# A change to a kernel

A Trainium2 kernel in raw Bass. Each change is traced through the code before it is run; then its result is given, and at the end why.

## The inputs

From the reference program:

~~~python
D_MODEL = 1024
BATCH = 1
SEQ = 256
DEPTH = 1
DEC_BATCH = 1
DEC_SEQ = 1024
PAST_LEN = 128
H_RET = 4
DK_RET = 128
DV_RET = 128
RET_CHUNK = 128
H_HG = 4
DK_HG = 128
DV_HG = 128
HG_CHUNK = 64
N_EXPERTS = 16
CAPACITY_FACTOR = 2
D_EXPERT = 2048
ROPE_BASE = 10000.0
NORM_EPS = 1e-6
RET_QK = H_RET * DK_RET
RET_V = H_RET * DV_RET
HG_K = H_HG * DK_HG
HG_V = H_HG * DV_HG
COL_SIZES = [RET_QK, RET_QK, RET_V, RET_V, HG_K, HG_V, HG_K, HG_K, HG_V, D_MODEL, D_MODEL]
D_IN = int(sum(COL_SIZES))
kernel_name = "hybrid_bidir_retention_hgrn2_ec_moe"
_drawn_inputs = setup_inputs
def setup_inputs(seed: int = 0) -> dict:
    key = jax.random.key(seed)
    ks = jax.random.split(key, 24)
    nrm = lambda k, shape, scale: jax.random.normal(k, shape, jnp.float32) * scale
    gain = lambda k, shape: 1.0 + 0.01 * jax.random.normal(k, shape, jnp.float32)
    L, D = DEPTH, D_MODEL
    return {
        "x_prompt": nrm(ks[0], (BATCH, SEQ, D), 1.0),
        "x_sample": nrm(ks[1], (DEC_BATCH, DEC_SEQ, D), 1.0),
        "c_prompt": nrm(ks[2], (BATCH, D), 1.0),
        "c_sample": nrm(ks[3], (DEC_BATCH, D), 1.0),
        "w_ada": nrm(ks[4], (L, D, 6 * D), 0.5 * D ** -0.5),
        "b_ada": nrm(ks[5], (L, 6 * D), 0.01),
        "g_pre1": gain(ks[6], (L, D)),
        "g_post1": gain(ks[7], (L, D)),
        "w_in": nrm(ks[8], (L, D, D_IN), D ** -0.5),
        "gn_ret": gain(ks[9], (L, RET_V)),
        "gn_hg": gain(ks[10], (L, HG_V)),
        "lb_logits": nrm(ks[11], (L + 1, HG_K), 0.5),
        "w_br_ret": nrm(ks[12], (L, RET_V, D), RET_V ** -0.5),
        "w_br_hg": nrm(ks[13], (L, HG_V, D), HG_V ** -0.5),
        "w_out": nrm(ks[14], (L, D, D), D ** -0.5),
        "g_pre2": gain(ks[15], (L, D)),
        "g_post2": gain(ks[16], (L, D)),
        "w_router": nrm(ks[17], (L, D, N_EXPERTS), D ** -0.5),
        "w_gate": nrm(ks[18], (L, N_EXPERTS, D, D_EXPERT), D ** -0.5),
        "w_up": nrm(ks[19], (L, N_EXPERTS, D, D_EXPERT), D ** -0.5),
        "w_down": nrm(ks[20], (L, N_EXPERTS, D_EXPERT, D), D_EXPERT ** -0.5),
    }
def setup_inputs(seed=0):
    import zlib
    import numpy as np
    out = dict(_drawn_inputs(seed))
    spreads = {}
    factors = {'g_pre1': 2.843,
     'g_post1': 3.163,
     'gn_ret': 6.272,
     'gn_hg': 5.029,
     'g_pre2': 2.682,
     'g_post2': 8.0}
    for name, (base, spread) in spreads.items():
        noise = np.random.default_rng([zlib.crc32(name.encode()), seed]).standard_normal(out[name].shape)
        drawn = base * np.exp(spread * noise) if base else spread * noise
        out[name] = __import__('jax').numpy.asarray(drawn.astype(out[name].dtype))
    for name, factor in factors.items():
        out[name] = (out[name] * factor).astype(out[name].dtype)
    return out
~~~

## The kernel

This version passes the check below. Parts that the changes do not touch are left out, as marked.

~~~python
from contextlib import ExitStack
import numpy as np
# ... lines 3 to 8 stand in the diff
ACT = mybir.ActivationFunctionType
AX_X = mybir.AxisListType.X
P = 128
D = 1024
KC = D // P
SEQS = (256, 1024)
NTOK = sum(SEQS)
NT = NTOK // P
TILE_GROUP = [0 if t < SEQS[0] // P else 1 for t in range(NT)]
FIRST_TILE = [TILE_GROUP.index(g) for g in range(2)]
LAST_TILE = [NT - 1 - TILE_GROUP[::-1].index(g) for g in range(2)]
HEADS = 4
NCOLG = 9
# ... lines 22 to 27 stand in the diff
CAPS = tuple(2 * s // NE for s in SEQS)
CAPT = sum(CAPS)
BLKS = [(0, 512), (512, 512), (1024, 256)]
TGRP = [(0, 4), (4, 4), (8, 2)]
def shape_constants():
# ... lines 33 to 39 left out
    ret = np.zeros((HEADS, P, 388), f)
    for h in range(HEADS):
# ... lines 42 to 63 left out
def phase_modulation(nc, t):
    with ExitStack() as ctx:
        sb = lambda n, s, d=F32: ctx.enter_context(nc.sbuf_tensor(n, s, d))
        sem = lambda n: ctx.enter_context(nc.semaphore("m_" + n))
# ... lines 68 to 71 left out
        NW = 4
# ... lines 73 to 94 left out
        s_w = [sem(f"w{i}") for i in range(NW)]
        s_x = [sem(f"x{i}") for i in range(NX)]
        s_csilu, s_mod, s_modsb, s_col = sem("csilu"), sem("mod"), sem("modsb"), sem("col")
        s_cols, s_ss, s_var, s_rstd, s_xn = sem("cols"), sem("ss"), sem("var"), sem("rstd"), sem("xn")
        s_xt, s_xact, s_xdve = sem("xt"), sem("xact"), sem("xdve")
# ... lines 100 to 102 left out
        w_in = t.w_in[0][:, 0:NCOLG * HEADS * P].rearrange("(c p) (g h x) -> c p h g x", p=P, g=NCOLG, h=HEADS)
# ... lines 104 to 106 left out
        def evacuate(eng, u):
# ... lines 108 to 110 left out
            for c in range(4):
# ... lines 112 to 114 left out
                if u % 2 == 0:
                    ins = eng.activation(dst, src, ACT.Identity, scale=a, bias=b)
                else:
                    ins = eng.tensor_scalar(dst, src, a, b, ALU.mult, ALU.add)
            ins.then_inc(s_xact if u % 2 == 0 else s_xdve, 1)
        block = ctx.enter_context(nc.Block())
        @block.sync
        def _(sp):
# ... lines 123 to 166 left out
        def _(pe):
# ... lines 168 to 204 left out
        def _(act):
            act.wait_ge(s_c, 32)
            act.activation(c_silu[:], c_raw[:], ACT.Silu).then_inc(s_csilu, 1)
            act.wait_ge(s_lb, 1)
            act.activation(lb_low[:], lb_diff[:], ACT.Sigmoid).then_inc(s_lb, 1)
            for j in range(NJ):
                i = (j - SQUARES) // 2
                if (j - SQUARES) % 2 == 0 and 0 <= i < NX:
                    act.wait_ge(s_x[i], 16)
                    for tl in (2 * i, 2 * i + 1):
                        act.drain()
                        act.activation(square[:, 0:D], x_sb[:, tl], ACT.Square,
                                       accum_out=ssum[:, tl:tl + 1]).then_inc(s_ss, 1)
                i = (j - NORM) // 2
                if (j - NORM) % 2 == 0 and 0 <= i < NX:
                    act.wait_ge(s_var, i + 1)
                    act.activation(ssum[:, 2 * i:2 * i + 2], ssum[:, 2 * i:2 * i + 2], ACT.Sqrt).then_inc(s_rstd, 1)
                if j == TURN:
                    act.wait_ge(s_cols, 1)
                if TURN <= j < TURN + NT:
                    evacuate(act, 2 * (j - TURN))
        @block.gpsimd
        def _(pool):
            for tl in range(1, NT, 2):
                pool.wait_ge(s_rstd, tl // 2 + 1)
                pool.tensor_scalar(x_sb[:, tl], x_sb[:, tl], ssum[:, tl:tl + 1], None, ALU.mult)
                pool.drain()
                pool.wait_ge(s_xn, tl)
                pool.sem_inc(s_xn, 1)
        @block.vector
        def _(dve):
# ... lines 236 to 241 left out
            def rows(j):
                dve.wait_ge(s_mod, j + 1)
                sl = columns_of(j)
# ... lines 245 to 290 left out
def phase_heads(nc, t):
    with ExitStack() as ctx:
        sb = lambda n, s, d=F32: ctx.enter_context(nc.sbuf_tensor(n, s, d))
        psum = lambda n: ctx.enter_context(nc.psum_tensor(n, [P, 512], F32))
        names = []
        def sem(n):
            names.append(ctx.enter_context(nc.semaphore("h_" + n)))
            return names[-1]
        w, rot, masks, leaves, ones = t.w_head, t.rot, t.masks, t.leaves, t.ones
        ret_c = sb("ret_c", [P, 388])
        cols = sb("cols", [P, 4])
# ... lines 302 to 333 left out
        s_store = ctx.enter_context(nc.semaphore("h_store"))
        s_a = sem("a")
        s_aact, s_advec = sem("aact"), sem("adve")
        s_sig = sem("sig")
# ... lines 338 to 344 left out
        s_t = sem("t")
# ... lines 346 to 348 left out
        s_prob, s_state, s_y, s_ycopy = sem("prob"), sem("state"), sem("y"), sem("ycopy")
        s_rec, s_sqrt, s_norm, s_out = sem("rec"), sem("sqrt"), sem("norm"), sem("out")
        s_yt = sem("yt")
        s_cols = sem("cols")
# ... lines 353 to 387 left out
        yT_dram = t.yT_dram
        def tiles(ap):
            return ap.rearrange("p (t x) -> p t x", x=P)
        with nc.Block() as block:
            @block.sync
            def _(sp):
                sp.sem_inc(s_store, 1)
        with nc.Fori(0, HEADS) as n:
            with nc.Block() as block:
                @block.sync
                def _(sp):
                    sp.dma_start(ret_c[:], t.c_ret[n]).then_inc(s_in, 16)
                    sp.wait_ge(s_a, len(units))
                    for c in range(KC):
                        sp.dma_start(w[:, c], w_next[c][:, n]).then_inc(s_next, 16)
                    for m in range(2):
                        sp.wait_ge(s_out, m + 1)
                        sp.dma_start(yT_dram[m, n], gated[:, 1 - m]).then_inc(s_store, 16)
                    sp.wait_ge(s_next, 16 * KC)
                @block.tensor
                def _(pe):
                    def project(u):
# ... lines 410 to 415 left out
                        bank = ps_a[u % 2]
# ... lines 417 to 446 left out
                    def item(i):
# ... lines 448 to 457 left out
                        for g in range(3):
# ... lines 459 to 461 left out
                            for x in range(m):
                                sl = slice((o + x) * P, (o + x + 1) * P)
# ... lines 464 to 492 left out
                    for g in range(3):
# ... lines 494 to 498 left out
                        for x in range(m):
                            sl = slice((o + x) * P, (o + x + 1) * P)
# ... lines 501 to 504 left out
                    def outputs(mixer, pr, values, qd, st):
                        for g in range(3):
# ... lines 507 to 509 left out
                            for x in range(m):
                                tl = o + x
                                sl = slice(tl * P, (tl + 1) * P)
# ... lines 513 to 535 left out
                def _(act):
# ... lines 537 to 592 left out
                    def ret_turned(tl):
                        u = tu("qk", tl)
                        act.wait_ge(s_t, u + 1)
                        sl = slice(tl * P, (tl + 1) * P)
# ... lines 597 to 638 left out
                def _(pool):
                    pool.wait_ge(s_cols, 1)
                    for d in range(2):
                        pool.wait_ge(s_ln, d + 1)
                        pool.tensor_scalar(logf[:, d, :, 1:129], logf[:, d, :, 1:129], LOG_FORGET_MIN, None,
                                           ALU.max).then_inc(s_lnc, 1)
                        pool.tensor_scalar(keyT[:, d], keyT[:, d], cols[:, 1:2], None, ALU.mult).then_inc(s_keys, 1)
                    for tl in range(NT):
                        pool.wait_ge(s_rm, tl + 1)
                        if tl >= 2:
                            pool.wait_ge(s_kd, 2 * (tl - 1))
                            pool.wait_ge(s_t, tu("qk", tl - 2) + 1)
                        mc, ms = (m12[:, tl % 2, k].rearrange("p (a h x) -> p a h x", a=2, h=2) for k in range(2))
                        o = qk[:, tl % 2].rearrange("p a (h x) -> p a h x", h=2)
                        pool.tensor_tensor(o[:, :, 0], mc[:, :, 0], ms[:, :, 1], ALU.subtract)
                        pool.tensor_tensor(o[:, :, 1], ms[:, :, 0], mc[:, :, 1], ALU.add).then_inc(s_rot, 1)
                @block.vector
                def _(dve):
# ... lines 657 to 704 left out
                    def mul(i):
# ... lines 706 to 720 left out
                        else:
                            m = LEVELS[kind]
                            o = halves(tiles(a), m)
                            first, second = (keyT[:, 0], qT[:]) if d == 0 else (qT[:], keyT[:, 1])
# ... lines 725 to 758 left out
                    def rotate(tl):
# ... lines 760 to 764 left out
                        for k in range(2):
                            ins = dve.tensor_tensor(m12[:, tl % 2, k].rearrange("p (a x) -> p a x", a=4),
# ... lines 767 to 784 left out
                    def chain(su0, st, decay):
                        for k in range(4):
# ... lines 787 to 789 left out
                            part = state_tiles[d][4 * (k % 2):4 * (k % 2) + 4]
# ... lines 791 to 807 left out
                    for g in range(3):
# ... lines 809 to 812 left out
                        dve.tensor_tensor(rprobs[:, o:o + m], src, ret_c[:, 0:P].unsqueeze(1).to_broadcast([P, m, P]),
                                          ALU.mult).then_inc(s_sfree, 1)
                    dve.drain()
                    dve.sem_inc(s_prob, 1)
# ... lines 817 to 837 left out
                    def normalise(mixer):
# ... lines 839 to 846 left out
                        dve.sem_inc(s_norm, 1)
# ... lines 848 to 850 left out
                    dve.wait_ge(s_sig, 1)
                    for mixer in range(2):
                        for g in range(3):
                            u = tu(f"y{mixer}", g)
                            o, m = BLKS[g]
                            dve.wait_ge(s_t, u + 1)
                            out = gated[:, 1 - mixer, o:o + m]
                            gain = cols[:, 3:4] if mixer == 0 else cols[:, 2:3]
                            dve.scalar_tensor_tensor(out=out, in0=ps_t[u % 2][:, 0:m], scalar=gain, in1=out,
                                                     op0=ALU.mult, op1=ALU.mult).then_inc(s_tdve, 1)
                        dve.drain()
                        dve.sem_inc(s_out, 1)
            with nc.Block() as block:
                @block.sync
                def _(sp):
                    for s in names:
                        sp.sem_clear(s)
        with nc.Block() as block:
# ... lines 869 to 949 stand in the diff
        @block.gpsimd
        def _(pool):
            pool.sem_inc(s_add, 2)
            with pool.Fori(0, KC // 2) as i:
                for u in range(UN):
                    o, m = BLKS[u % 3]
                    pool.wait_ge(s_part, i * UN + (u + 1))
                    pool.tensor_tensor(t.mergedT[:, i * 2 + u // 3, o:o + m], part[:, u % 2, 0, 0:m],
                                       part[:, u % 2, 1, 0:m], ALU.add).then_inc(s_add, 1)
def phase_residual(nc, t):
    with ExitStack() as ctx:
        sb = lambda n, s, d=F32: ctx.enter_context(nc.sbuf_tensor(n, s, d))
        sem = lambda n: ctx.enter_context(nc.semaphore("r_" + n))
        psum = lambda n: ctx.enter_context(nc.psum_tensor(n, [P, 512], F32))
# ... lines 964 to 990 left out
        block = ctx.enter_context(nc.Block())
        @block.sync
        def _(sp):
# ... lines 994 to 1007 left out
            sp.wait_ge(s["done"], 3)
# ... lines 1009 to 1015 left out
        def _(pool):
            pool.memset(zero[:], 0.0).then_inc(s["zero"], 1)
            for tl in range(NT):
                pool.wait_ge(s["scaled"], tl + 1)
                pool.wait_ge(s_x[tl % 3], 16 * (tl // 3 + 1))
                pool.tensor_tensor(x1[:, tl % 3], x1[:, tl % 3], x[:, tl % 3], ALU.add).then_inc(s["x1"], 1)
        @block.tensor
        def _(pe):
# ... lines 1024 to 1061 left out
            for g, (o, m) in enumerate(TGRP):
                bank = [ps_o[0][0], ps_o[0][1], ps_o[1][0]][g]
# ... lines 1064 to 1067 left out
        def _(act):
            def squares(tl):
                act.wait_ge(s["o"], tl + 1)
                for hf in range(2):
                    ins = act.activation(junk[:, hf * 512:(hf + 1) * 512], ps_o[tl % 2][hf][:], ACT.Square,
# ... lines 1073 to 1087 left out
            def modulate(tl):
# ... lines 1089 to 1092 left out
                for c in range(4):
                    ins = act.activation(h2T[:, tl % 2, c], ps_t[0][:, c * P:(c + 1) * P], ACT.Identity,
# ... lines 1095 to 1107 left out
        def _(dve):
# ... lines 1109 to 1117 left out
            def scaled(tl):
# ... lines 1119 to 1123 left out
                for hf in range(2):
                    sl = slice(hf * 512, (hf + 1) * 512)
                    ins = dve.scalar_tensor_tensor(out=x1[:, tl % 3, sl], in0=ps_o[tl % 2][hf][:],
# ... lines 1127 to 1129 left out
                dve.sem_inc(s["scaled"], 1)
            def modulate(tl):
# ... lines 1132 to 1135 left out
                for c in range(4):
                    ins = dve.tensor_scalar(h2T[:, tl % 2, 4 + c], ps_t[1][:, c * P:(c + 1) * P],
                                            t.scale2[:, 4 + c, g:g + 1], t.shift2[:, 4 + c, g:g + 1], ALU.mult, ALU.add)
                ins.then_inc(s["tv"], 1)
# ... lines 1140 to 1157 left out
            dve.tensor_tensor(lg[:], lp, mx[:].unsqueeze(2).to_broadcast([P, NT, NE]), ALU.subtract).then_inc(s["sm"], 1)
# ... lines 1159 to 1163 left out
            dve.tensor_tensor(lg[:], lg[:], mx[:].unsqueeze(2).to_broadcast([P, NT, NE]), ALU.mult).then_inc(s["aff"], 1)
            for g, (o, m) in enumerate(BLKS):
                bank = [ps_o[0][0], ps_o[0][1], ps_o[1][0]][g]
                dve.wait_ge(s["at"], g + 1)
                dve.tensor_copy(affT[:, o:o + m], bank[0:NE, 0:m]).then_inc(s["done"], 1)
# ... lines 1169 to 1172 left out
def phase_choice(nc, t):
    with ExitStack() as ctx:
        sb = lambda n, s, d=F32: ctx.enter_context(nc.sbuf_tensor(n, s, d))
        sem = lambda n: ctx.enter_context(nc.semaphore("c_" + n))
        CS, CP = CAPS[1], CAPS[0]
        HALF = SEQS[1] // 2
        R = 3 * NE
        aff = sb("aff", [R, HALF])
        best = sb("best", [R, CS])
        found = sb("found", [R, CS], U32)
        foundf = sb("foundf", [R, CS])
        flip = sb("flip", [P, P])
        cols = sb("cols_c", [P, 2, R])
        first = sb("first", [P, NE])
# ... lines 1187 to 1193 stand in the diff
            for h in range(2):
                o = SEQS[0] + h * HALF
                sp.dma_start(aff[h * NE:(h + 1) * NE], t.aff_dram[:, o:o + HALF]).then_inc(s_a, 16)
            sp.dma_start(aff[2 * NE:R, 0:SEQS[0]], t.aff_dram[:, 0:SEQS[0]]).then_inc(s_a, 16)
            sp.dma_start(flip[:], t.c_flip).then_inc(s_flip, 16)
            for j in range(4):
                expert_load(sp, t, t.ring, j, 0, j, t.s_ring[j])
        @block.vector
        def _(dve):
            dve.memset(aff[2 * NE:R, SEQS[0]:HALF], -1.0)
            dve.drain()
            dve.wait_ge(s_a, 48)
# ... lines 1206 to 1214 left out
            dve.sem_inc(s_f, 1)
            dve.wait_ge(s_t, 1)
            dve.tensor_copy(cols[:], ps[:, 0:2 * R].rearrange("p (k r) -> p k r", k=2)).then_inc(s_cols, 1)
# ... lines 1218 to 1221 left out
            dve.wait_ge(s_b, 1)
# ... lines 1223 to 1237 left out
        def _(pe):
            pe.wait_ge(s_f, 1)
            pe.transpose(ps[:, 0:R], best[:], t.ident[0:R, 0:R])
            pe.transpose(ps[:, R:2 * R], foundf[:], t.ident[0:R, 0:R]).then_inc(s_t, 1)
            pe.wait_ge(s_flip, 16)
            pe.wait_ge(s_cols, 1)
            for k in range(2):
                mm = pe.matmul(ps_b[:, k * NE:(k + 1) * NE], flip[:], cols[:, k, NE:2 * NE], start=True, stop=True)
            mm.then_inc(s_b, 1)
def phase_experts(nc, t):
# ... lines 1248 to 1250 left out
    with ExitStack() as ctx:
        sb = lambda n, s, d=F32: ctx.enter_context(nc.sbuf_tensor(n, s, d))
        sem = lambda n: ctx.enter_context(nc.semaphore("e_" + n))
# ... lines 1254 to 1259 left out
        yT = sb("yT_e", [P, KC, CAPT])
# ... lines 1261 to 1276 left out
        s_xt = sem("xt")
        s_xact, s_xdve = sem("xact"), sem("xdve")
# ... lines 1279 to 1283 left out
        s_add = sem("add")
# ... lines 1285 to 1287 left out
        block = ctx.enter_context(nc.Block())
        @block.sync
        def _(sp):
            with sp.Fori(0, NE - 1) as e:
                for j in range(NJ):
                    sp.wait_ge(s_down, e * NQ + 2 * (j + 1))
                    expert_load(sp, t, t.ring, j % 4, e if j < 4 else e + 1, (j + 4) % NJ, t.s_ring[j % 4])
            sp.dma_start(t.gate2[:], t.gates_dram[1].unsqueeze(0).to_broadcast([P, 2, D])).then_inc(s_last, 16)
            sp.dma_start(t.x1_sb[:], t.x1_dram.rearrange("(t p) d -> p t d", p=P)).then_inc(s_last, 16)
            for j in range(4):
                sp.wait_ge(s_down, (NE - 1) * NQ + 2 * (j + 1))
                expert_load(sp, t, t.ring, j, NE - 1, j + 4, t.s_ring[j])
            sp.wait_ge(s_last, 32)
        @block.gpsimd
        def _(pool):
# ... lines 1303 to 1319 left out
            with pool.Fori(0, NE) as e:
# ... lines 1321 to 1323 left out
                pool.wait_ge(s_xt, e * 3 + 3)
# ... lines 1325 to 1331 left out
                pool.indirect_dma_start(out=t.moe_dram, out_offset=bass.IndirectOffsetOnAxis(ap=now_s[:, 0:1], axis=0),
                                        in_=out_s[:], in_offset=None, compute_op=ALU.add).then_inc(s_add, 16)
                pool.indirect_dma_start(out=t.moe_dram, out_offset=bass.IndirectOffsetOnAxis(ap=now_p[:, 0:1], axis=0),
                                        in_=out_p[:], in_offset=None, compute_op=ALU.add).then_inc(s_add, 16)
                pool.wait_ge(s_add, e * 32 + 32)
                take_waits()
                pool.sem_inc(s_stored, 1)
        @block.tensor
        def _(pe):
            def turn_rows(bank):
                for k, c in enumerate(chunks(bank)):
                    o = k * CAPT
                    pe.transpose(ps_t[bank][:, o:o + CS], rows_s[:, c * P:(c + 1) * P], t.ident[:])
                    mm = pe.transpose(ps_t[bank][:, o + CS:o + CAPT], rows_p[:, c * P:(c + 1) * P], t.ident[0:CP, 0:CP])
                mm.then_inc(s_xt, 1)
# ... lines 1347 to 1359 left out
            def down(q, e):
                j, f = divmod(q, 2)
# ... lines 1362 to 1369 left out
            for bank in range(3):
                turn_rows(bank)
            with pe.Fori(0, NE) as e:
                pe.wait_ge(s_xact, e * 2 + 2)
                pe.wait_ge(s_xdve, e + 1)
                for q in range(NQ):
                    gate_up(q, e)
                    if q >= 1:
                        down(q - 1, e)
                pe.wait_ge(s_rows, e * 32 + 64)
# ... lines 1380 to 1387 stand in the diff
                    bank = out_banks[k]
                    if k < 2:
                        pe.wait_ge(s_ydve, e * 2 + (k + 1))
                    if k in (0, 2):
                        pe.wait_ge(s_xact, e * 2 + (3 + k // 2))
                    elif k == 1:
                        pe.wait_ge(s_xdve, e + 2)
                    n, o = (CS, 0) if k < 2 else (CP, CS)
                    for c in range(4):
                        mm = pe.transpose(bank[0:n, c * P:(c + 1) * P], yT[:, 4 * (k % 2) + c, o:o + n], t.ident[:])
                    mm.then_inc(s_yt, 1)
        def rows_to_xT(eng, bank, act):
            for k, c in enumerate(chunks(bank)):
                for g, (o, n) in ((1, (0, CS)), (0, (CS, CP))):
                    dst, src = xT[:, c, o:o + n], ps_t[bank][:, k * CAPT + o:k * CAPT + o + n]
                    a, b = t.scale2[:, c, g:g + 1], t.shift2[:, c, g:g + 1]
                    ins = eng.activation(dst, src, ACT.Identity, scale=a, bias=b) if act else \
                        eng.tensor_scalar(dst, src, a, b, ALU.mult, ALU.add)
            return ins
        @block.scalar
        def _(act):
            act.sem_inc(s_oact, 1)
            act.wait_ge(s_xt, 1)
            rows_to_xT(act, 0, True).then_inc(s_xact, 1)
            act.wait_ge(s_xt, 3)
            rows_to_xT(act, 2, True).then_inc(s_xact, 1)
            with act.Fori(0, NE) as e:
# ... lines 1415 to 1417 left out
                act.wait_ge(s_xt, e * 3 + 4)
                rows_to_xT(act, 0, True).then_inc(s_xact, 1)
                act.wait_ge(s_down, e * NQ + NQ)
                act.activation(yT[:, 3:6], ps_y[1][:, 0:3 * CAPT].rearrange("p (c n) -> p c n", c=3),
                               ACT.Copy).then_inc(s_yact, 1)
                act.wait_ge(s_xt, e * 3 + 6)
                rows_to_xT(act, 2, True).then_inc(s_xact, 1)
# ... lines 1425 to 1431 left out
        def _(dve):
            dve.sem_inc(s_hid, 2)
            dve.sem_inc(s_odve, 1)
            dve.wait_ge(s_xt, 2)
            rows_to_xT(dve, 1, False).then_inc(s_xdve, 1)
            with dve.Fori(0, NE) as e:
                for q in range(NQ):
                    dve.wait_ge(s_silu, e * NQ + (q + 1))
                    dve.tensor_tensor(hid[:, q % 2], silu[:, q % 2], ps_gu[q % 2][:, CAPT:2 * CAPT],
                                      ALU.mult).then_inc(s_hid, 1)
                dve.wait_ge(s_oact, e * 2 + 1)
                dve.tensor_copy(gate_s[:], t.gate_s[:, bass.ds(e, 1)])
# ... lines 1444 to 1454 stand in the diff
                dve.wait_ge(s_yt, e * 4 + 4)
                dve.tensor_scalar(out_p[:, 512:D], ps_gu[1][0:CP, :], gate_p[:, 0:1], None, ALU.mult).then_inc(s_odve, 1)
def phase_output(nc, t):
    with ExitStack() as ctx:
        sb = lambda n, s, d=F32: ctx.enter_context(nc.sbuf_tensor(n, s, d))
        sem = lambda n: ctx.enter_context(nc.semaphore("o_" + n))
        moe = sb("moe", [P, NT, D])
        x1, gate = t.x1_sb, t.gate2
# ... lines 1463 to 1475 stand in the diff
                sp.wait_ge(s_y, tl + 1)
                sp.dma_start(outs[g][o:o + P], x1[:, tl]).then_inc(s_st, 16)
            sp.wait_ge(s_st, 16 * NT)
        @block.scalar
        def _(act):
            def root(tl):
# ... lines 1482 to 1488 stand in the diff
                    root(tl - 1)
            root(NT - 1)
        @block.vector
        def _(dve):
            def variance(tl):
                v = ss[:, tl:tl + 1]
                dve.wait_ge(s_ss, tl + 1)
                dve.tensor_scalar(v, v, 1.0 / D, EPS, ALU.mult, ALU.add)
                dve.drain()
                dve.reciprocal(v, v).then_inc(s_var, 1)
            variance(0)
            for tl in range(NT):
                if tl + 1 < NT:
                    variance(tl + 1)
                dve.wait_ge(s_std, tl + 1)
                dve.scalar_tensor_tensor(out=moe[:, tl], in0=moe[:, tl], scalar=ss[:, tl:tl + 1],
                                         in1=gate[:, TILE_GROUP[tl]], op0=ALU.mult, op1=ALU.mult).then_inc(s_moe, 1)
        @block.gpsimd
        def _(pool):
            for tl in range(NT):
                pool.wait_ge(s_moe, tl + 1)
                pool.tensor_tensor(x1[:, tl], x1[:, tl], moe[:, tl], ALU.add).then_inc(s_y, 1)
class Tensors:
    pass
def build_program(nc, ins, outs, stop=99):
    t = Tensors()
    t.x_prompt, t.x_sample, t.c_prompt, t.c_sample = (ins["x_prompt"], ins["x_sample"], ins["c_prompt"], ins["c_sample"])
    t.w_ada, t.b_ada, t.g_pre1, t.g_post1 = (ins["w_ada"], ins["b_ada"], ins["g_pre1"], ins["g_post1"])
    t.w_in, t.gn_ret, t.gn_hg, t.lb_logits = (ins["w_in"], ins["gn_ret"], ins["gn_hg"], ins["lb_logits"])
    t.w_br_ret, t.w_br_hg, t.w_out, t.g_pre2 = (ins["w_br_ret"], ins["w_br_hg"], ins["w_out"], ins["g_pre2"])
    t.g_post2, t.w_router, t.w_gate, t.w_up = (ins["g_post2"], ins["w_router"], ins["w_gate"], ins["w_up"])
    t.w_down, t.c_ident, t.c_rot, t.c_ret = (ins["w_down"], ins["c_ident"], ins["c_rot"], ins["c_ret"])
    t.c_masks, t.c_leaves, t.c_flip = ins["c_masks"], ins["c_leaves"], ins["c_flip"]
    t.y_prompt, t.y_sample = outs["y_prompt"], outs["y_sample"]
# ... lines 1523 to 1528 stand in the diff
    t.aff_dram = scratch("aff_dram", (NE, NTOK))
    t.w_gate_v, t.w_up_v = (w[0].rearrange("e (k p) (j f) -> e p j k f", p=P, f=256) for w in (t.w_gate, t.w_up))
    t.w_down_v = t.w_down[0].rearrange("e (j c p) d -> e p j c d", p=P, c=2)
    with ExitStack() as ctx:
        sb = lambda n, s, d=F32: ctx.enter_context(nc.sbuf_tensor(n, s, d))
# ... lines 1534 to 1536 left out
        t.head_cols = sb("head_cols", [P, HEADS, 4])
        with ExitStack() as mix:
            t.hT = mix.enter_context(nc.sbuf_tensor("hT", [P, KC, NTOK], F32))
            with ExitStack() as heads:
                hsb = lambda n, s, d=F32: heads.enter_context(nc.sbuf_tensor(n, s, d))
                t.w_head = hsb("w_head", [P, KC, NCOLG, P])
                t.rot = hsb("rot", [P, SEQS[1] // P, 2, 64])
                t.masks = hsb("masks", [P, 2 * len(LEVELS), P], U8)
                t.leaves = hsb("leaves", [P, 2, P])
                t.ones = hsb("ones", [P, P])
                phase_modulation(nc, t)
# ... lines 1548 to 1553 stand in the diff
            t.gate1 = mix.enter_context(nc.sbuf_tensor("gate1", [P, 2, D], F32))
            t.s_next = mix.enter_context(nc.semaphore("next"))
            phase_merge(nc, t)
            if stop <= 2:
                return DUMP(t)
# ... lines 1559 to 1562 left out
        t.s_ring = [ctx.enter_context(nc.semaphore(f"ring{i}")) for i in range(4)]
        t.gate_s, t.gate_p = sb("gate_s", [CAPS[1], NE]), sb("gate_p", [CAPS[0], NE])
        t.idx_s, t.idx_p = sb("idx_s", [CAPS[1], NE + 1], U32), sb("idx_p", [CAPS[0], NE + 1], U32)
# ... lines 1566 to 1571 left out
_INS = ["x_prompt", "x_sample", "c_prompt", "c_sample", "w_ada", "b_ada", "g_pre1", "g_post1", "w_in", "gn_ret",
        "gn_hg", "lb_logits", "w_br_ret", "w_br_hg", "w_out", "g_pre2", "g_post2", "w_router", "w_gate", "w_up", "w_down"]
def kernel(**inputs):
# ... lines 1575 to 1577 left out
    arrays, ins, outs = {}, {}, {}
    for prefix, group in (("in_", {n: inputs[n] for n in _INS}), ("const_", shape_constants())):
        for name, a in group.items():
# ... lines 1581 to 1583 left out
            ins[key] = nc.dram_tensor(prefix + name, a.shape, mybir.dt.from_np(a.dtype), kind="ExternalInput").ap()
    for name, s in (("y_prompt", SEQS[0]), ("y_sample", SEQS[1])):
        outs[name] = nc.dram_tensor("out_" + name, (1, s, D), F32, kind="ExternalOutput").ap()
# ... lines 1587 to 1589 left out
~~~

## The check

Each version is built for the chip and then run in the instruction-level simulator with its race detector on. The run must end, and the outputs must be finite and agree with the reference within bounds. A version can fail by a data race, a semaphore race, a deadlock, NaN or inf, wrong values, a read of memory that it has not written, or a refusal by the build. The simulator fills memory that was never written with NaN and refuses most reads of bytes that still belong to an earlier tile.

## Change 1, to the kernel above

~~~diff
--- before.py
+++ after.py
@@ -3,6 +3,7 @@
 import concourse.bass as bass
 from concourse import mybir
 F32 = mybir.dt.float32
+F32R = mybir.dt.float32r
 U32 = mybir.dt.uint32
 U8 = mybir.dt.uint8
 ALU = mybir.AluOpType
@@ -22,6 +23,7 @@
 QR, KR, VR, GR, QH, IH, FF, FB, GH = range(NCOLG)
 LEVELS = (64, 32, 16, 8, 4)
 EPS = 1e-6
+HIGH_BITS = 0xFFFFF000
 LOG_FORGET_MIN = -20.0
 NE = 16
 DE = 2048
@@ -869,81 +871,206 @@
             @block.sync
             def _(sp):
                 sp.wait_ge(s_store, 1 + 32 * HEADS)
-def phase_merge(nc, t):
+def split_products(pe, out, w_high, w_low, x_high, x_low, start, stop):
+    pe.matmul(out, w_high, x_high, start=start, stop=False)
+    pe.matmul(out, w_high, x_low, start=False, stop=False)
+    return pe.matmul(out, w_low, x_high, start=False, stop=stop)
+def load_branch(sp, t, o, h):
+    for m in range(2):
+        sp.dma_start(t.w_br[:, h, m], t.w_br_v[m][o]).then_inc(t.s_branch if h == 0 else t.s_branch1, 16)
+def phase_branch_gates(nc, t):
     with ExitStack() as ctx:
         sb = lambda n, s, d=F32: ctx.enter_context(nc.sbuf_tensor(n, s, d))
-        sem = lambda n: ctx.enter_context(nc.semaphore("g_" + n))
-        yT = sb("yT", [P, 2, HEADS, NTOK])
+        sem = lambda n: ctx.enter_context(nc.semaphore("z_" + n))
         w_z = sb("w_z", [P, 2, 2, KC, P])
-        w_br = sb("w_br", [P, 2, 2, HEADS, P])
+        w_high, w_low = (sb(n, [P, 2, 2, KC, P], F32R) for n in ("w_high", "w_low"))
+        h_high, h_low = (sb(n, [P, KC, NTOK], F32R) for n in ("h_high", "h_low"))
+        cut = sb("cut", [P, 2, 1024])
         sig = sb("sig", [P, 2, 2, 512])
-        part = sb("part", [P, 2, 2, 512])
-        ps = [[ctx.enter_context(nc.psum_tensor(f"ps_g{i}{k}", [P, 512], F32)) for k in range(4)] for i in range(2)]
-        s_y, s_mm, s_sig, s_free, s_part, s_add = (sem(n) for n in ("y", "mm", "sig", "free", "part", "add"))
+        ps = [[ctx.enter_context(nc.psum_tensor(f"ps_z{i}{k}", [P, 512], F32)) for k in range(2)] for i in range(2)]
+        s_mm, s_sig = sem("mm"), sem("sig")
+        s_store = [sem(f"store{i}") for i in range(2)]
+        s_cut, s_high, s_low = sem("cut"), sem("high"), sem("low")
         s_w = [sem(f"w{i}") for i in range(2)]
         ZA = NCOLG * HEADS * P
         w_zv = t.w_in[0][:, ZA:ZA + 2 * D].rearrange("(c p) (z o x) -> z o p c x", p=P, z=2, o=KC)
-        w_bv = [w[0].rearrange("(h p) (o x) -> o p h x", p=P, o=KC) for w in (t.w_br_ret, t.w_br_hg)]
         UN = 6
+        PIECES = [("h", 0, 0), ("h", 0, 2), ("w", 0, 0), ("h", 0, 4), ("h", 0, 6), ("w", 0, 1),
+                  ("h", 1, 0), ("h", 1, 2), ("h", 1, 4), ("h", 1, 6), ("h", 2, 0), ("h", 2, 4), ("w", 1, 0), ("w", 1, 1)]
+        NPC = len(PIECES)
+        def piece(k):
+            what, n, x = PIECES[k]
+            if what == "w":
+                return [a[:, n, x] for a in (w_z, w_high, w_low)]
+            o, m = BLKS[n]
+            c = 1024 // m
+            return [a[:, x:x + c, o:o + m] for a in (t.hT, h_high, h_low)]
+        def cut_of(k, like):
+            return cut[:, k % 2].rearrange("p (a b) -> p a b", b=like.shape[2])
+        def cut_and_low(dve, k, count, raw, low):
+            if count is not None:
+                dve.wait_ge(s_high, count)
+            dve.tensor_scalar(cut_of(k, raw).bitcast(U32), raw.bitcast(U32), HIGH_BITS, None,
+                              ALU.bitwise_and).then_inc(s_cut, 1)
+            dve.drain()
+            dve.tensor_tensor(low, raw, cut_of(k, raw), ALU.subtract).then_inc(s_low, 1)
+        def done(what, n, x):
+            if what == "w":
+                return PIECES.index((what, n, x)) + 1
+            step = 1024 // BLKS[n][1]
+            return PIECES.index((what, n, x // step * step)) + 1
         block = ctx.enter_context(nc.Block())
         @block.sync
         def _(sp):
             def load(o, h):
                 for z in range(2):
                     sp.dma_start(w_z[:, h, z], w_zv[z][o]).then_inc(s_w[h], 16)
-                for m in range(2):
-                    sp.dma_start(w_br[:, h, m], w_bv[m][o]).then_inc(s_w[h], 16)
             load(0, 0)
+            load(1, 1)
+            def store(i, u):
+                o, m = BLKS[u % 3]
+                sp.wait_ge(s_sig, i * UN + (u + 1))
+                sp.dma_start(t.sig_dram[i * 2 + u // 3][:, :, o:o + m], sig[:, u % 2, :, 0:m]).then_inc(s_store[u % 2], 16)
+            load_branch(sp, t, 0, 0)
+            sp.wait_ge(s_low, NPC)
             for m in range(2):
-                sp.dma_start(yT[:, m], t.yT_dram[m].rearrange("h p n -> p h n")).then_inc(s_y, 16)
-            load(1, 1)
+                sp.dma_start(t.yT[:, m], t.yT_dram[m].rearrange("h p n -> p h n")).then_inc(t.s_branch, 16)
+            with sp.Fori(0, KC // 2 - 1) as i:
+                for h in range(2):
+                    for b in range(3):
+                        store(i, 3 * h + b)
+                    sp.wait_ge(s_mm, i * UN + 3 * (h + 1))
+                    load(i * 2 + (2 + h), h)
+            for u in range(UN):
+                store(KC // 2 - 1, u)
+            for k in range(2):
+                sp.wait_ge(s_store[k], 16 + 16 * (UN // 2) * (KC // 2))
+        @block.vector
+        def _(dve):
+            for k in range(NPC):
+                if PIECES[k][0] == "w":
+                    dve.wait_ge(s_w[PIECES[k][1]], 32)
+                raw, _, low = piece(k)
+                cut_and_low(dve, k, k - 1 if k >= 2 else None, raw, low)
+            with dve.Fori(0, KC // 2 - 1) as i:
+                for h in range(2):
+                    dve.wait_ge(s_w[h], i * 32 + 64)
+                    for z in range(2):
+                        n = NPC + 2 * h + z
+                        cut_and_low(dve, n, i * 4 + (n - 1), w_z[:, h, z], w_low[:, h, z])
+        @block.scalar
+        def _(act):
+            for k in range(2):
+                act.sem_inc(s_store[k], 16)
+            def sigmoids(i, u):
+                o, m = BLKS[u % 3]
+                act.wait_ge(s_mm, i * UN + (u + 1))
+                act.wait_ge(s_store[u % 2], i * 8 * UN + 16 * (u // 2 + 1))
+                for z in range(2):
+                    ins = act.activation(sig[:, u % 2, z, 0:m], ps[u % 2][z][:, 0:m], ACT.Sigmoid)
+                ins.then_inc(s_sig, 1)
+            for k in range(NPC):
+                raw, high, _ = piece(k)
+                act.wait_ge(s_cut, k + 1)
+                act.activation(high, cut_of(k, raw), ACT.Copy).then_inc(s_high, 1)
+            with act.Fori(0, KC // 2 - 1) as i:
+                for h in range(2):
+                    for b in range(3):
+                        sigmoids(i, 3 * h + b)
+                    for z in range(2):
+                        n = NPC + 2 * h + z
+                        act.wait_ge(s_cut, i * 4 + (n + 1))
+                        act.activation(w_high[:, h, z], cut_of(n, w_z[:, h, z]), ACT.Copy).then_inc(s_high, 1)
+            for u in range(UN):
+                sigmoids(KC // 2 - 1, u)
+        @block.tensor
+        def _(pe):
+            def split_done(pieces):
+                pe.wait_ge(s_high, pieces)
+                pe.wait_ge(s_low, pieces)
+            def unit(i, u, first):
+                h, b = divmod(u, 3)
+                o, m = BLKS[b]
+                if not first or u >= 2:
+                    pe.wait_ge(s_sig, i * UN + (u - 1))
+                for z in range(2):
+                    if first:
+                        split_done(done("w", h, z))
+                    elif b == 0 and z == 0:
+                        split_done(i * 4 + (NPC - 2 + 2 * h))
+                    for c in range(KC):
+                        if first and h == 0 and z == 0:
+                            split_done(done("h", b, c))
+                        mm = split_products(pe, ps[u % 2][z][:, 0:m], w_high[:, h, z, c], w_low[:, h, z, c],
+                                            h_high[:, c, o:o + m], h_low[:, c, o:o + m], c == 0, c == KC - 1)
+                mm.then_inc(s_mm, 1)
+            for u in range(UN):
+                unit(0, u, True)
+            with pe.Fori(1, KC // 2) as i:
+                for u in range(UN):
+                    unit(i, u, False)
+def phase_merge(nc, t):
+    with ExitStack() as ctx:
+        sb = lambda n, s, d=F32: ctx.enter_context(nc.sbuf_tensor(n, s, d))
+        sem = lambda n: ctx.enter_context(nc.semaphore("g_" + n))
+        yT, w_br = t.yT, t.w_br
+        NR = 3
+        sig = sb("sig_g", [P, NR, 2, 512])
+        part = sb("part", [P, 2, 2, 512])
+        ps = [[ctx.enter_context(nc.psum_tensor(f"ps_g{i}{k}", [P, 512], F32)) for k in range(2)] for i in range(2)]
+        s_mm, s_free, s_part, s_add = (sem(n) for n in ("mm", "free", "part", "add"))
+        s_sig = [sem(f"sig{i}") for i in range(NR)]
+        UN = 6
+        block = ctx.enter_context(nc.Block())
+        @block.sync
+        def _(sp):
+            def load_sig(i, u):
+                o, m = BLKS[u % 3]
+                sp.dma_start(sig[:, u % NR, :, 0:m], t.sig_dram[i * 2 + u // 3][:, :, o:o + m]).then_inc(s_sig[u % NR], 16)
+            for b in range(3):
+                load_sig(0, b)
+            load_branch(sp, t, 1, 1)
             sp.dma_start(t.w_out_sb[:], t.w_out[0].rearrange("(c p) n -> p c n", p=P)).then_inc(t.s_next, 16)
             sp.dma_start(t.gate1[:], t.gates_dram[0].unsqueeze(0).to_broadcast([P, 2, D])).then_inc(t.s_next, 16)
             sp.dma_start(t.w_r[:], t.w_router[0].rearrange("(c p) n -> p c n", p=P)).then_inc(t.s_next, 16)
+            def next_sig(i, u):
+                sp.wait_ge(s_free, i * UN + (u + 3))
+                load_sig(i + (u + 3) // UN, (u + 3) % UN)
             with sp.Fori(0, KC // 2 - 1) as i:
                 for h in range(2):
-                    sp.wait_ge(s_mm, i * UN + 3 * (h + 1))
-                    load(i * 2 + (2 + h), h)
+                    for b in range(3):
+                        next_sig(i, 3 * h + b)
+                    load_branch(sp, t, i * 2 + (2 + h), h)
+            for b in range(3):
+                next_sig(KC // 2 - 1, b)
         @block.tensor
         def _(pe):
             with pe.Fori(0, KC // 2) as i:
                 for h in range(2):
-                    pe.wait_ge(s_w[h], i * 64 + 64)
+                    if h == 0:
+                        pe.wait_ge(t.s_branch, i * 32 + 64)
+                    else:
+                        pe.wait_ge(t.s_branch1, i * 32 + 32)
                     for b, (o, m) in enumerate(BLKS):
                         u = 3 * h + b
                         pe.wait_ge(s_free, i * UN + (u + 1))
-                        bank = ps[u % 2]
-                        for z in range(2):
-                            for c in range(KC):
-                                pe.matmul(bank[z][:, 0:m], w_z[:, h, z, c], t.hT[:, c, o:o + m],
-                                          start=(c == 0), stop=(c == KC - 1))
-                        if u == 0:
-                            pe.wait_ge(s_y, 32)
                         for z in range(2):
                             for c in range(HEADS):
-                                mm = pe.matmul(bank[2 + z][:, 0:m], w_br[:, h, z, c], yT[:, 1 - z, c, o:o + m],
+                                mm = pe.matmul(ps[u % 2][z][:, 0:m], w_br[:, h, z, c], yT[:, 1 - z, c, o:o + m],
                                                start=(c == 0), stop=(c == HEADS - 1))
                         mm.then_inc(s_mm, 1)
-        @block.scalar
-        def _(act):
-            with act.Fori(0, KC // 2) as i:
-                for u in range(UN):
-                    o, m = BLKS[u % 3]
-                    act.wait_ge(s_mm, i * UN + (u + 1))
-                    for z in range(2):
-                        ins = act.activation(sig[:, u % 2, z, 0:m], ps[u % 2][z][:, 0:m], ACT.Sigmoid)
-                    ins.then_inc(s_sig, 1)
         @block.vector
         def _(dve):
             dve.sem_inc(s_free, 2)
             with dve.Fori(0, KC // 2) as i:
                 for u in range(UN):
                     o, m = BLKS[u % 3]
-                    dve.wait_ge(s_sig, i * UN + (u + 1))
+                    dve.wait_ge(s_mm, i * UN + (u + 1))
+                    dve.wait_ge(s_sig[u % NR], i * 32 + 16 * (u // NR + 1))
                     dve.wait_ge(s_add, i * UN + (u + 1))
                     for z in range(2):
-                        ins = dve.tensor_tensor(part[:, u % 2, z, 0:m], sig[:, u % 2, z, 0:m],
-                                                ps[u % 2][2 + z][:, 0:m], ALU.mult)
+                        ins = dve.tensor_tensor(part[:, u % 2, z, 0:m], sig[:, u % NR, z, 0:m],
+                                                ps[u % 2][z][:, 0:m], ALU.mult)
                     ins.then_inc(s_free, 1)
                     dve.drain()
                     dve.sem_inc(s_part, 1)
@@ -1187,7 +1314,7 @@
         place = sb("place", [P, NE])
         ps = ctx.enter_context(nc.psum_tensor("ps_c", [P, 512], F32))
         ps_b = ctx.enter_context(nc.psum_tensor("ps_cb", [P, 512], F32))
-        s_a, s_flip, s_pad, s_f, s_t, s_cols, s_b = (sem(n) for n in ("a", "flip", "pad", "f", "t", "cols", "b"))
+        s_a, s_flip, s_f, s_t, s_cols, s_b = (sem(n) for n in ("a", "flip", "f", "t", "cols", "b"))
         block = ctx.enter_context(nc.Block())
         @block.sync
         def _(sp):
@@ -1380,8 +1507,8 @@
                 pe.wait_ge(s_oact, e * 2 + 1)
                 pe.wait_ge(s_odve, e * 2 + 1)
                 turn_rows(0)
+                turn_rows(1)
                 down(NQ - 1, e)
-                turn_rows(1)
                 turn_rows(2)
                 pe.wait_ge(s_yact, e + 1)
                 for k in range(4):
@@ -1444,11 +1571,11 @@
                 dve.tensor_copy(gate_p[:], t.gate_p[:, bass.ds(e, 1)])
                 dve.drain()
                 dve.sem_inc(s_gate, 1)
+                dve.wait_ge(s_xt, e * 3 + 5)
+                rows_to_xT(dve, 1, False).then_inc(s_xdve, 1)
                 dve.wait_ge(s_down, e * NQ + NQ)
                 dve.tensor_copy(yT[:, 0:3], ps_y[0][:, 0:3 * CAPT].rearrange("p (c n) -> p c n", c=3)).then_inc(s_ydve, 1)
                 dve.tensor_copy(yT[:, 6:8], ps_y[2][:, 0:2 * CAPT].rearrange("p (c n) -> p c n", c=2)).then_inc(s_ydve, 1)
-                dve.wait_ge(s_xt, e * 3 + 5)
-                rows_to_xT(dve, 1, False).then_inc(s_xdve, 1)
                 dve.wait_ge(s_stored, e + 1)
                 dve.wait_ge(s_yt, e * 4 + 2)
                 dve.tensor_scalar(out_s[:, 512:D], ps_t[1][:], gate_s[:, 0:1], None, ALU.mult).then_inc(s_odve, 1)
@@ -1463,13 +1590,14 @@
         junk = sb("junk_o", [P, D])
         ss = sb("ss_o", [P, NT])
         s_ss, s_var, s_std, s_moe, s_y, s_st = (sem(n) for n in ("ss", "var", "std", "moe", "y", "st"))
-        s_m = [sem(f"m{i}") for i in range(NT)]
+        s_m = [sem(f"m{i}") for i in range(NT // 2)]
         outs = [t.y_prompt[0], t.y_sample[0]]
         block = ctx.enter_context(nc.Block())
         @block.sync
         def _(sp):
-            for tl in range(NT):
-                sp.dma_start(moe[:, tl], t.moe_dram[tl * P:(tl + 1) * P]).then_inc(s_m[tl], 16)
+            for k in range(NT // 2):
+                sl = slice(2 * k, 2 * k + 2)
+                sp.dma_start(moe[:, sl], t.moe_dram.rearrange("(t p) d -> p t d", p=P)[:, sl]).then_inc(s_m[k], 16)
             for tl in range(NT):
                 g = TILE_GROUP[tl]
                 o = (tl - FIRST_TILE[g]) * P
@@ -1482,7 +1610,7 @@
                 act.wait_ge(s_var, tl + 1)
                 act.activation(ss[:, tl:tl + 1], ss[:, tl:tl + 1], ACT.Sqrt).then_inc(s_std, 1)
             for tl in range(NT):
-                act.wait_ge(s_m[tl], 16)
+                act.wait_ge(s_m[tl // 2], 16)
                 act.drain()
                 act.activation(junk[:], moe[:, tl], ACT.Square, accum_out=ss[:, tl:tl + 1]).then_inc(s_ss, 1)
                 if tl >= 1:
@@ -1523,6 +1651,7 @@
     scratch = lambda n, s: nc.dram_tensor(n, s, F32).ap()
     t.gates_dram = scratch("gates_dram", (2, 2, D))
     t.yT_dram = scratch("yT_dram", (2, HEADS, P, NTOK))
+    t.sig_dram = scratch("sig_dram", (KC, P, 2, NTOK))
     t.x1_dram = scratch("x1_dram", (NTOK, D))
     t.xn_dram = scratch("xn_dram", (NTOK, D))
     t.moe_dram = scratch("moe_dram", (NTOK, D))
@@ -1548,6 +1677,12 @@
                 phase_heads(nc, t)
             if stop <= 1:
                 return DUMP(t)
+            t.yT = t.hT[:].rearrange("p (m h) n -> p m h n", m=2)
+            t.w_br = mix.enter_context(nc.sbuf_tensor("w_br", [P, 2, 2, HEADS, P], F32))
+            t.w_br_v = [w[0].rearrange("(h p) (o x) -> o p h x", p=P, o=KC) for w in (t.w_br_ret, t.w_br_hg)]
+            t.s_branch = mix.enter_context(nc.semaphore("branch"))
+            t.s_branch1 = mix.enter_context(nc.semaphore("branch1"))
+            phase_branch_gates(nc, t)
             t.mergedT = mix.enter_context(nc.sbuf_tensor("mergedT", [P, KC, NTOK], F32))
             t.w_out_sb = mix.enter_context(nc.sbuf_tensor("w_out_sb", [P, KC, D], F32))
             t.w_r = mix.enter_context(nc.sbuf_tensor("w_r", [P, KC, NE], F32))
~~~

### Trace

1. Hunks, in order.
   - `F32R` and `HIGH_BITS` are added.
   - New `split_products`, `load_branch` and `phase_branch_gates`: buffers `w_z`, `w_high`, `w_low`, `h_high`, `h_low`, `cut`, `sig`; four banks `ps_z`; semaphores `mm`, `sig`, `store0/1`, `cut`, `high`, `low`, `w0/1`.
   - `phase_merge` drops the gate matmuls and the scalar block. It reads `sig_g` (3 slots) from DRAM and uses four banks and `s_sig[0..2]`.
   - `phase_choice` drops `s_pad`.
   - `phase_experts` moves `turn_rows(1)` before the last `down`, and the DVE `rows_to_xT` before its `s_down` wait.
   - `phase_output` loads `moe` in pairs, with `s_m` halved.
   - `build_program` adds `sig_dram`, `t.yT` (a view of `hT`), `t.w_br`, `s_branch` and `s_branch1`.

2. Space in the new phase, bytes per partition: `hT` 40960, `w_br` 8192, `w_z` 16384, `w_high` and `w_low` 32768, `h_high` and `h_low` 81920, `cut` 8192, `sig` 8192. The sum is 196608. The Trainium skill puts about 208 KiB (212992) as usable, so 16384 remain for `head_cols` (64) and the long-lived tensors of lines 1534-1536, which are left out. The heads' buffers are released earlier. The total cannot be closed exactly, but the margin is not near 5 KiB on the printed part.

3. Shapes of the pieces. A `w` piece is `w_z[:, n, x]`, [128, 8, 128], 1024 elements. An `h` piece with m=512 has c=2; with m=256, c=4. `cut_of` views 1024 elements with `b=like.shape[2]`, 128, 512 or 256, so every form matches. The list has 8 pieces for blocks 0 and 1 (4 each), 2 for block 2 and 4 for w: NPC = 14. `done("h", 2, 5)` rounds 5 to 4 and finds `("h", 2, 4)`, so each lookup exists.

4. Operand legality and values. The AND runs on uint32 views of both sides on DVE; bit operations pass raw bits, immediate included, by the Trainium skill's page on DVE scalar operands and raw-bit mode. The mask keeps sign, exponent and 11 mantissa bits. The remainder `raw - cut` has at most 12 significant bits. `high` is written as F32R by ACT, `low` as F32R by DVE, so the matmul operands are produced in their own dtype. How the builder encodes a Python integer above 2^31 is not printed. The three products leave out only low times low, a term of about 2^-24.

5. Is `cut` overwritten too early? Piece k=2 waits `s_high >= 1`, so ACT has read piece 0; k=13 waits 12. DVE's own read of the old slot lies before the preceding piece's `drain`. In the loop at i=0, n=14 waits 13, which is piece 12, the same slot; at i=1, n=14 is global piece 18 and waits 17, global piece 16. Four pieces a trip keep the parity. Between AND and subtract stands `dve.drain()`. The slot is guarded at all three points.

6. PE in the first trip: unit 0 waits `done("w",0,0)` = 3, then for c=0 waits 1, c=2 waits 2, c=4 waits 4, c=6 waits 5, on both `s_high` and `s_low`. Unit 3 waits 13, then 14. At i=1, h=0 the wait is 4+12 = 16, i.e. 14 plus the two pieces of half 0; h=1 waits 18. At i=3 they are 24 and 26; DVE and ACT post 14+12 = 26. The counts meet exactly.

7. Banks: unit N=6i+u writes `ps[u % 2]` after `s_sig >= N-1`, so unit N-2 has been read. Each group starts with `start=c == 0` only in its first product and has its own bank per z, so no other group clears its bits.

8. Weight reload: `load(i*2+(2+h), h)` follows `s_mm >= 6i+3(h+1)`. PE then has finished with `w_high` and `w_low`, and its earlier waits on `s_low` show that DVE has read `w_z`. DVE waits `s_w[h] >= 64` at i=0 (32 plus two DMAs), 128 at i=2; no later load on that semaphore is in flight then. Columns reach 2*2+3 = 7.

9. Stores. ACT seeds 16. At i=0, u=0 waits 16, u=2 waits 32 (store of u=0 landed), u=4 waits 48; at i=1, u=0 waits 64 = 16+48. Only one store per semaphore is in flight, since the next needs a sigmoid that waited for it. The final wait is 16+16*3*4 = 208, and 12 stores were posted on each, so `sig_dram` is complete before the merge reads it.

10. Could this circle? ACT does all 14 highs before any sigmoid; these need only DVE, which needs only ACT and the loads. SP's `s_low >= 14` therefore passes, then stores flow. In trip i ACT posts three sigmoids before waiting for the reloaded half's cut; SP's reload needs those stores and `s_mm`. Nothing waits back on that cut except later PE trips. No cycle appears.

11. `t.yT` overwrites `hT`. Who still reads `hT`? Only DVE's AND and subtract; ACT reads `cut`, PE reads `h_high` and `h_low`. `sp.wait_ge(s_low, NPC)` precedes the DMA, so the last read is over. Its arrival is caught in the merge: `s_branch >= 64` = two `w_br` and two `yT` DMAs. `yT_dram` itself was awaited by `s_store, 1 + 32 * HEADS`.

12. Merge. `sig` loads: unit N frees to `s_free` N+3, and `next_sig` waits exactly N+3 before loading N+3 into the same slot. Loads are 3+18+3 = 24. DVE waits `s_sig[u % 3]` at 16 and 32 in i=0, 48 for u=0 in i=1, 128 for u=5 in i=3. Slots carry one load at a time.

13. `load_branch` in the merge lost the explicit `s_mm` wait. It follows `next_sig(i, 3h+2)`, whose `s_free` comes from DVE after `dve.wait_ge(s_mm, ...)`, so PE has finished with `w_br[:, h]`. The next waits, 96 on `s_branch` and 64 on `s_branch1`, match two DMAs each. The removed `s_y` wait is replaced by the 64; DVE now waits `s_mm` directly in place of ACT's chain. PE's `s_free >= N+1` means unit N-2 has been read.

14. `s_pad`: none of the printed choice lines uses it; the left-out ones cannot be checked.

15. Experts. `turn_rows(1)` writes `ps_t[1]` after `s_odve >= 2e+1`, all earlier DVE output reads, and `s_xdve >= e+1`, the earlier xT read. DVE's early write to `xT` waits `s_xt >= 3e+5`; by the Trainium skill's TensorE page matmuls complete in program order, so `gate_up(NQ-1, e)` has finished reading. The last `down` needs `s_hid`, posted before this wait, and `turn_rows(1)` needs nothing DVE posts later in e. The bank declarations are left out; the old order already had `turn_rows(0)` ahead of `down`.

16. Output: `moe[:, 2k:2k+2]` and the rearranged DRAM slice are both [128, 2, 1024]. ACT waits `s_m[tl // 2] >= 16`; DVE follows through `s_ss`, `s_var`, `s_std`. The indices 0..4 exist.

17. Weighed: no fault was found. The riskiest access is the DMA of `yT` over `hT`, closed by `sp.wait_ge(s_low, NPC)`. What remains open is the builder's handling of the uint32 mask and the unseen persistent SBUF. The forecast is a pass.

Verdict before the run: it passes the check (chance of passing: 83 in 100).

### Result

The version passed the check.

## Why change 1 passed

A near version failed with a semaphore race:

~~~text
SemaphoreRace: Activation (I-2799) waits for semaphore $166 z_store >= 48, which can be met by SP (I-2548) (incremented it to 48) and also by SP (I-2556) (incremented it to 64): on hardware the wait may pass after either.
~~~

From that version to this one (the hunks that bear on the fault; 12 others are left out):

~~~diff
--- before.py
+++ after.py
@@ -886,5 +889,6 @@
         sig = sb("sig", [P, 2, 2, 512])
         ps = [[ctx.enter_context(nc.psum_tensor(f"ps_z{i}{k}", [P, 512], F32)) for k in range(2)] for i in range(2)]
-        s_mm, s_sig, s_store = sem("mm"), sem("sig"), sem("store")
+        s_mm, s_sig = sem("mm"), sem("sig")
+        s_store = [sem(f"store{i}") for i in range(2)]
         s_cut, s_high, s_low = sem("cut"), sem("high"), sem("low")
         s_w = [sem(f"w{i}") for i in range(2)]
@@ -927,5 +931,9 @@
                 o, m = BLKS[u % 3]
                 sp.wait_ge(s_sig, i * UN + (u + 1))
-                sp.dma_start(t.sig_dram[i * 2 + u // 3][:, :, o:o + m], sig[:, u % 2, :, 0:m]).then_inc(s_store, 16)
+                sp.dma_start(t.sig_dram[i * 2 + u // 3][:, :, o:o + m], sig[:, u % 2, :, 0:m]).then_inc(s_store[u % 2], 16)
+            load_branch(sp, t, 0, 0)
+            sp.wait_ge(s_low, NPC)
+            for m in range(2):
+                sp.dma_start(t.yT[:, m], t.yT_dram[m].rearrange("h p n -> p h n")).then_inc(t.s_branch, 16)
             with sp.Fori(0, KC // 2 - 1) as i:
                 for h in range(2):
@@ -936,5 +944,6 @@
             for u in range(UN):
                 store(KC // 2 - 1, u)
-            sp.wait_ge(s_store, 16 * UN * (KC // 2) + 32)
+            for k in range(2):
+                sp.wait_ge(s_store[k], 16 + 16 * (UN // 2) * (KC // 2))
         @block.vector
         def _(dve):
@@ -952,9 +961,10 @@
         @block.scalar
         def _(act):
-            act.sem_inc(s_store, 32)
+            for k in range(2):
+                act.sem_inc(s_store[k], 16)
             def sigmoids(i, u):
                 o, m = BLKS[u % 3]
                 act.wait_ge(s_mm, i * UN + (u + 1))
-                act.wait_ge(s_store, i * 16 * UN + 16 * (u + 1))
+                act.wait_ge(s_store[u % 2], i * 8 * UN + 16 * (u // 2 + 1))
                 for z in range(2):
                     ins = act.activation(sig[:, u % 2, z, 0:m], ps[u % 2][z][:, 0:m], ACT.Sigmoid)
~~~

The change could most easily have broken at the two-slot `sig` staging buffer, where two stores to `sig_dram` may be in flight together. The near version counted both slots on one `s_store`, seeded with `act.sem_inc(s_store, 32)`. Unit 2 waited for 48, meaning that unit 0's store had landed, but unit 1's store incremented the same semaphore. The message names it: `z_store >= 48` can be met by the SP increment to 48 "and also by" the one to 64. The message does not name the units; by the counts they are likely units 0 and 1.

This version gives each slot a semaphore: `s_store[u % 2]`, seeded with 16. Unit 2 waits `s_store[0] >= 32`, which only unit 0's store can supply. Unit 2's own store needs `s_sig`, posted after that wait, so one store per semaphore is in flight. The final wait is 16 + 16·3·4 = 208 on each.

The rule comes from the message, and the Trainium skill's DMA page agrees: two DMAs in flight that share one semaphore can fill each other's count, so where a wait is for one of them alone, each slot needs its own.

The other new overlap, `yT` loaded over `hT`, is held by `sp.wait_ge(s_low, NPC)`: DVE alone reads `hT`, and its last subtract has then finished.

On a chip. No chip run of this version is shown, and a pass in the simulator leaves that open.

The trace in hindsight. The forecast was right. Step 9 decided it: it recounted 16, 32, 48, 64 and 208 per slot and noted "Only one store per semaphore is in flight", the property whose lack failed the near version. Step 11 closed the overwrite of `hT`. Step 10 is too narrow where it says that nothing waits back on the reloaded half's cut "except later PE trips": ACT waits for half 0's cut before unit 3's sigmoid, and PE's unit 5 of the same trip waits for that sigmoid through `s_sig`. Its conclusion stands, since half 0's reload needs only units 0 to 2 of the trip. Step 17 ranked the `yT` DMA as riskiest; the near run broke at the store instead. Steps 2, 14 and 15 rested partly on left-out lines: persistent SBUF, uses of `s_pad`, and bank declarations. The pass settles for the build and the simulator that the space fits, that no hidden line needs `s_pad`, and that the uint32 mask and the reordered `turn_rows(1)` are accepted.

To carry over. Where DMA stores leave a multi-slot staging buffer and a wait is to show one slot alone free, check that slots whose stores can be in flight together have separate semaphores, and that the next store on each is ordered after the wait for the previous one or after the increments which that wait counts. A shared running count with two stores in flight does not tell which slot is free.
